# A change to a kernel

A Trainium2 kernel in Tile. Each change is traced through the code before it is run; then its result is given, and at the end why.

## The inputs

From the reference program:

~~~python
D_MODEL = 1024
BATCH = 1
SEQ = 512
DEPTH = 2
GRID_W = 64
CTX_LEN = 256
MLA_HEADS = 4
MLA_Q_RANK = 256
MLA_KV_RANK = 128
MLA_NOPE = 128
MLA_ROPE = 64
MLA_V = 128
MLA_SCALE = (MLA_NOPE + MLA_ROPE) ** -0.5
Q_BLOCK = 128
ROPE_BASE = 10000.0
ML_HEADS = 4
ML_DH = 64
ML_W = ML_HEADS * ML_DH
ML_CHUNK = 128
LRU_W = 256
LRU_BLOCKS = 4
LRU_BD = LRU_W // LRU_BLOCKS
CONV_W = 4
CONV_LEFT = 2
LRU_C = 8.0
D_FF = 4 * D_MODEL
EPS = 1e-6
MLA_IN = MLA_Q_RANK + MLA_KV_RANK + MLA_ROPE
ML_IN = 4 * ML_W + 4 * ML_HEADS
LRU_IN = 2 * LRU_W
D_IN = MLA_IN + ML_IN + LRU_IN
MIX_W = MLA_HEADS * MLA_V + ML_W + LRU_W
kernel_name = "hymba_style_mla_mlstm_rglru_diffusion_trunk"
_drawn_inputs = setup_inputs
def setup_inputs(seed: int = 0) -> dict:
    key = jax.random.key(seed)
    ks = jax.random.split(key, 24)
    L = DEPTH
    nrm = lambda k, shape, s: jax.random.normal(k, shape, jnp.float32) * s
    gk = jax.random.split(ks[11], 4)
    f_bias = jnp.linspace(3.0, 6.0, ML_HEADS, dtype=jnp.float32)
    ml_gate_bias = jnp.concatenate([
        nrm(gk[0], (L, ML_HEADS), 0.1),
        f_bias + nrm(gk[1], (L, ML_HEADS), 0.1),
        nrm(gk[2], (L, ML_HEADS), 0.1),
        f_bias + nrm(gk[3], (L, ML_HEADS), 0.1)], axis=-1)
    a0 = jax.random.uniform(ks[18], (L, 2, LRU_W), jnp.float32, minval=0.9, maxval=0.999)
    return {
        "x": nrm(ks[0], (BATCH, SEQ, D_MODEL), 1.0),
        "c": nrm(ks[1], (BATCH, D_MODEL), 1.0),
        "ctx": nrm(ks[2], (BATCH, CTX_LEN, D_MODEL), 1.0),
        "c_ctx": nrm(ks[3], (D_MODEL,), 1.0),
        "w_mod": nrm(ks[4], (L, D_MODEL, 6 * D_MODEL), 0.5 * D_MODEL ** -0.5),
        "b_mod": nrm(ks[5], (L, 6 * D_MODEL), 0.02),
        "w_in": nrm(ks[6], (L, D_MODEL, D_IN), D_MODEL ** -0.5),
        "mla_g_q": 1.0 + nrm(ks[7], (L, MLA_Q_RANK), 0.1),
        "mla_w_uq": nrm(ks[8], (L, MLA_Q_RANK, MLA_HEADS * (MLA_NOPE + MLA_ROPE)), MLA_Q_RANK ** -0.5),
        "mla_g_kv": 1.0 + nrm(ks[9], (L, MLA_KV_RANK), 0.1),
        "mla_w_ukv": nrm(ks[10], (L, MLA_KV_RANK, MLA_HEADS * (MLA_NOPE + MLA_V)), MLA_KV_RANK ** -0.5),
        "ml_gate_bias": ml_gate_bias,
        "lru_conv_w": nrm(ks[12], (L, CONV_W, LRU_W), CONV_W ** -0.5),
        "lru_conv_b": nrm(ks[13], (L, LRU_W), 0.02),
        "lru_w_a": nrm(ks[14], (L, 2, LRU_BLOCKS, LRU_BD, LRU_BD), LRU_BD ** -0.5),
        "lru_b_a": nrm(ks[15], (L, 2, LRU_W), 0.02),
        "lru_w_x": nrm(ks[16], (L, 2, LRU_BLOCKS, LRU_BD, LRU_BD), LRU_BD ** -0.5),
        "lru_b_x": nrm(ks[17], (L, 2, LRU_W), 0.02),
        "lru_lam": jnp.log(a0) - jnp.log1p(-a0),
        "w_out": nrm(ks[19], (L, MIX_W, D_MODEL), MIX_W ** -0.5),
        "w_ff1": nrm(ks[20], (L, D_MODEL, D_FF), D_MODEL ** -0.5),
        "w_ff2": nrm(ks[21], (L, D_FF, D_MODEL), D_FF ** -0.5),
        "final_g": 1.0 + nrm(ks[22], (D_MODEL,), 0.1),
    }
def setup_inputs(seed=0):
    import zlib
    import numpy as np
    out = dict(_drawn_inputs(seed))
    spreads = {}
    factors = {'mla_g_q': 8.0, 'mla_g_kv': 6.301, 'lru_conv_b': 4.437, 'lru_b_a': 31.519, 'lru_b_x': 8.0}
    for name, (base, spread) in spreads.items():
        noise = np.random.default_rng([zlib.crc32(name.encode()), seed]).standard_normal(out[name].shape)
        drawn = base * np.exp(spread * noise) if base else spread * noise
        out[name] = __import__('jax').numpy.asarray(drawn.astype(out[name].dtype))
    for name, factor in factors.items():
        out[name] = (out[name] * factor).astype(out[name].dtype)
    return out
~~~

## The kernel

This version passes the check below. Parts that the changes do not touch are left out, as marked.

~~~python
from contextlib import ExitStack
import numpy as np
import concourse.bass as bass
import concourse.tile as tile
from concourse import mybir
from concourse._compat import with_exitstack
F32 = mybir.dt.float32
F32R = mybir.dt.float32r
I32 = mybir.dt.int32
AF = mybir.ActivationFunctionType
OP = mybir.AluOpType
AX = mybir.AxisListType
PSUM = bass.MemoryType.PSUM
L = 2
D = 1024
NK = 8
SEQ = 512
CTX = 256
T = CTX + SEQ
NB = T // 128
NF = 32
FB = 4
NMR = 5
EPS = 1e-6
H = 4
NOPE = 128
ROPE = 64
VD = 128
QR = 256
KVR = 128
SCALE = (NOPE + ROPE) ** -0.5
DH = 64
GRID_W = 64
NEG = -1e30
COL_CONVW, COL_CONVB, COL_BA, COL_BX, COL_LAM = 0, 8, 10, 14, 18
COL_GQ, COL_GKV, COL_GB, COL_BMOD = 22, 24, 25, 26
NCOL_L = 74
COL_FG = L * NCOL_L
COL_C = COL_FG + 8
NCOLS = COL_C + 16
CST_ID, CST_COS, CST_SIN, CST_MASK = 0, 128, 128 + SEQ, 128 + 2 * SEQ
NCST = 1408
BOTH = [(0, CTX), (CTX, T)]
LAT = [(CTX, T)]
HALVES = [(CTX, CTX + SEQ // 2), (CTX + SEQ // 2, T)]
PO = 1024 - T
@with_exitstack
def trunk_kernel(ctx, tc, ins, out, dbg=None):
    nc = tc.nc
    dma = nc.sync.dma_start
    act = nc.scalar.activation
    V = nc.vector
    mm = nc.tensor.matmul
    const = ctx.enter_context(tc.tile_pool(name="const", bufs=1))
    wp = ctx.enter_context(tc.tile_pool(name="wp", bufs=3))
    sl = ctx.enter_context(tc.tile_pool(name="sl", bufs=1))
    sp = ctx.enter_context(tc.tile_pool(name="sp", bufs=2))
    pp = ctx.enter_context(tc.tile_pool(name="pp", bufs=1, space=PSUM))
    dp = ctx.enter_context(tc.tile_pool(name="dp", bufs=1, space=bass.MemoryType.DRAM))
    gdma = nc.gpsimd.dma_start
    SLOTS = {"u": 16, "z": 16, "lx": 4, "ls": 4, "aw": 3}
    SB = 3120
    def slot(tag, name, dt=F32, shape=None):
        return view(sl.tile([128, SB // 4], dt, tag=tag, bufs=SLOTS[tag], name=name), shape)
    def view(t, shape):
        if shape is None:
            return t[:, :T]
        n = int(np.prod(shape))
        names = "abcd"[:len(shape)]
        return t[:, :n].rearrange(f"p ({' '.join(names)}) -> p {' '.join(names)}",
                                  **{c: v for c, v in zip(names[1:], shape[1:])})
    def ps2(name="p2"):
        return pp.tile([128, 1024], F32, tag="p2", bufs=3, name=name)
    def ps1(name="p1"):
        return pp.tile([128, 512], F32, tag="p1", bufs=2, name=name)
    def dump(key, ap):
        if dbg is not None and key in dbg:
            dma(dbg[key], ap)
    ident = const.tile([128, 128], F32, name="ident")
    dma(ident, ins["cst"][:, CST_ID:CST_ID + 128])
    cols = const.tile([128, NCOLS], F32, name="cols")
    dma(cols, ins["cols"])
    x = [const.tile([128, T], F32, name=f"x{k}") for k in range(NK)]
    cst = const.tile([128, NCST - 128], F32, name="cst")
    cosT, sinT = cst[:, 0:SEQ], cst[:, SEQ:2 * SEQ]
    mask = cst[:, 2 * SEQ:2 * SEQ + 256].rearrange("p (d t) -> p d t", d=2)
    ones = const.tile([128, 1], F32, name="ones")
    nc.any.memset(ones, 1.0)
    nhalf = const.tile([128, 24], F32, name="nhalf")
    nc.any.memset(nhalf, -0.5)
    fold = const.tile([128, 2], F32, name="fold")
    V.reduce_sum(fold, ident.rearrange("p (j r) -> p r j", j=4)[:, 0:2], axis=AX.X)
    def col(l, c):
        return cols[:, l * NCOL_L + c:l * NCOL_L + c + 1]
    def run(g):
        for _ in g:
            pass
    def chain(*gens):
        for g in gens:
            yield from g
    def until(cond):
        while not cond():
            yield 0.3
    def slow(g, f):
        for c in g:
            yield f * c
    def weave(*gens):
        at = [[0.0, i, g] for i, g in enumerate(gens)]
        while any(e[2] is not filler for e in at):
            e = min(at)
            c = next(e[2], None)
            if c is None:
                at.remove(e)
            else:
                e[0] += c
                yield c
    def split_raw(src, shape):
        raw = wp.tile(shape, F32, tag="raw", bufs=3, name="raw")
        dma(raw, src)
        hi = wp.tile(shape, F32R, tag="whi", name="whi")
        lo = wp.tile(shape, F32R, tag="wlo", name="wlo")
        nc.scalar.copy(hi, raw)
        V.tensor_tensor(lo, raw, hi.bitcast(F32), op=OP.subtract)
        return hi, lo
    def split_act(src, a, b, tag, name, shape=None, tag2=None):
        hi = slot(tag, name + "h", F32R, shape)
        lo = slot(tag2 or tag, name + "l", F32R, shape)
        h, w = (hi[:, a:b], lo[:, a:b]) if shape is None else (hi, lo)
        nc.scalar.copy(h, src)
        V.tensor_tensor(w, src, h.bitcast(F32), op=OP.subtract)
        return hi, lo
    PASSES = ((0, 0), (0, 1), (1, 0))
    def mm3(dst, w, r, first, last):
        for i, (a, b) in enumerate(PASSES):
            mm(dst, w[a], r[b], start=first and i == 0, stop=last and i == 2)
    def dense(ps, wk, rk, segs, M=128):
        n = len(wk)
        for k in range(n):
            for i, (a, b) in enumerate(PASSES):
                for t0, t1 in segs:
                    mm(ps[:M, PO + t0:PO + t1], wk[k][a], rk[k][b][:, t0:t1],
                       start=(k == 0 and i == 0), stop=(k == n - 1 and i == 2))
            yield 1e-3 * (segs[-1][1] - segs[0][0]) * 1.3
    def rsqrt(v, n):
        y = sp.tile([128, 24], F32, tag="rsq", bufs=2, name="rsq")[:, :n]
        nc.gpsimd.tensor_tensor(y, v, nhalf[:, :n], op=OP.pow)
        return y
    class Norm:
        def __init__(self, segs, n, name):
            self.segs, self.n, self.name = segs, n, name
            self.acc = None
        def add(self, c, segs=None):
            a, e = (segs or self.segs)[0][0], (segs or self.segs)[-1][1]
            if self.acc is None:
                self.acc, self.has = slot("z", self.name + "acc"), set()
            if a not in self.has:
                self.has.add(a)
                act(self.acc[:, a:e], c[:, a:e], AF.Square)
            else:
                sq = slot("aw", self.name + "sq")
                act(sq[:, a:e], c[:, a:e], AF.Square)
                V.tensor_tensor(self.acc[:, a:e], self.acc[:, a:e], sq[:, a:e], op=OP.add)
        def columns(self, seg, out=None):
            a, e = seg
            nb = (e - a) // 128
            ps = ps1("nps")
            for i in range(nb):
                mm(ps[:, i:i + 1], self.acc[:, a + 128 * i:a + 128 * i + 128], ones, start=True, stop=True)
            v = sp.tile([128, 24], F32, tag="rsv", bufs=2, name="rsv")
            V.tensor_scalar(v[:, :nb], ps[:, :nb], 1.0 / self.n, EPS, op0=OP.mult, op1=OP.add)
            return ps, rsqrt(v[:, :nb], nb)
        def rinv(self, seg):
            ps, y = self.columns(seg)
            for i in range((seg[1] - seg[0]) // 128):
                mm(ps[:, 128 * i:128 * i + 128], y[:, i:i + 1].to_broadcast([128, 128]), ident, start=True, stop=True)
            return ps[:, :seg[1] - seg[0]]
    cs = const.tile([128, NK, 32], F32, name="cs")
    nc.any.memset(cs, 0.0)
    act(cs[:, :, 0:2], cols[:, COL_C:COL_C + 16].rearrange("p (k r) -> p k r", r=2), AF.Silu)
    modv = [const.tile([128, 6, NK, 2], F32, name=f"mod{l}") for l in range(L)]
    def mod_vec(l, v, pace):
        ps = ps1("modp")
        for k in range(NK):
            w = wp.tile([128, D], F32, tag="raw", bufs=3, name="modw")
            dma(w, ins["w_mod"][k * 128:(k + 1) * 128, v * D:(v + 1) * D])
            for j in range(4):
                mm(ps[32 * j:32 * j + 32, :256], cs[:, k, :], w[:, 256 * j:256 * j + 256],
                   start=(k == 0), stop=(k == NK - 1))
            if k < NK - 1:
                yield pace
        st = sp.tile([128, 256], F32, tag="vw", bufs=2, name="modst")
        V.tensor_copy(st, ps[:, :256])
        pt = ps1("modt")
        for hh in range(2):
            nc.tensor.transpose(pt[:, 128 * hh:128 * hh + 128], st[:, 128 * hh:128 * hh + 128], ident)
        b0 = l * NCOL_L + COL_BMOD + v * NK
        for hh in range(2):
            o = modv[l][:, v].rearrange("p (j e) r -> p e j r", e=2)[:, hh]
            i0 = pt[:, 128 * hh:128 * hh + 128].rearrange("p (j r) -> p j r", j=4)[:, :, 0:2]
            i1 = cols[:, b0:b0 + NK].rearrange("p (j e) -> p e j", e=2)[:, hh].unsqueeze(2).to_broadcast([128, 4, 2])
            V.tensor_tensor(o, i0, i1, op=OP.add)
        if v in (1, 4):
            V.tensor_scalar(modv[l][:, v], modv[l][:, v], 1.0, None, op0=OP.add)
        yield pace
    def mod_rows():
        cb = [[slot("z", "cb", shape=[512]) for _ in range(2)] for _ in range(2)]
        for r in range(2):
            ps = ps2("cbp")
            for k in range(NK):
                mm(ps[:, 128 * k:128 * k + 128], cs[:, k, r:r + 1].to_broadcast([128, 128]), ident, start=True, stop=True)
            for i in range(2):
                nc.scalar.copy(cb[r][i], ps[:, 512 * i:512 * i + 512])
        return cb, slot("z", "modjunk", shape=[512])
    def mod_dot(l, v, pace, rows):
        cb, junk = rows
        acc = sp.tile([128, NK, 2, 2], F32, tag="modacc", bufs=1, name="modacc")
        for m in range(NK):
            w = wp.tile([128, D], F32, tag="raw", bufs=3, name="modw")
            dma(w, ins["w_modT"][6 * l + v - NMR, m])
            for r in range(2):
                for i in range(2):
                    V.scalar_tensor_tensor(junk, w[:, 512 * i:512 * i + 512], 1.0, cb[r][i], op0=OP.mult, op1=OP.mult,
                                           accum_out=acc[:, m, i, r:r + 1])
            yield pace
        o = modv[l][:, v]
        V.tensor_tensor(o, acc[:, :, 0], acc[:, :, 1], op=OP.add)
        b0 = l * NCOL_L + COL_BMOD + v * NK
        V.tensor_tensor(o, o, cols[:, b0:b0 + NK].unsqueeze(2).to_broadcast([128, NK, 2]), op=OP.add)
        if v in (1, 4):
            V.tensor_scalar(o, o, 1.0, None, op0=OP.add)
        yield pace
    def mod_load(l, v, j, tags):
        ws = []
        for i, tag in enumerate(tags):
            w = slot(tag, "modw", shape=[2, 256])
            dma(w, ins["w_mod"][256 * i:256 * i + 256, v * D + 256 * j:v * D + 256 * j + 256]
                .rearrange("(k p) c -> p k c", p=128))
            ws.append(w)
        return ws
    def mod_block(l, v, j, ws):
        ps = ps1("modp")
        for k in range(NK):
            mm(ps[32 * (k % 4):32 * (k % 4) + 32, :256], cs[:, k, :], ws[k // 2][:, k % 2], start=(k < 4), stop=(k >= 4))
        st = sp.tile([128, 256], F32, tag="vw", bufs=2, name="modst")
        V.tensor_copy(st, ps[:, :256])
        pt = ps1("modt")
        b0 = l * NCOL_L + COL_BMOD + v * NK + 2 * j
        for hh in range(2):
            mm(pt[:, 2 * hh:2 * hh + 2], st[:, 128 * hh:128 * hh + 128], fold, start=True, stop=True)
        V.tensor_tensor(modv[l][:, v, 2 * j:2 * j + 2], pt[:, 0:4].rearrange("p (h r) -> p h r", r=2),
                        cols[:, b0:b0 + 2].unsqueeze(2).to_broadcast([128, 2, 2]), op=OP.add)
        if v in (1, 4):
            V.tensor_scalar(modv[l][:, v, 2 * j:2 * j + 2], modv[l][:, v, 2 * j:2 * j + 2], 1.0, None, op0=OP.add)
    def cond(seg):
        return 1 if seg[0] == 0 else 0
    def new_u():
        return [(slot("u", "uh", F32R), slot("u", "ul", F32R)) for _ in range(NK)]
    def modulated(l, v, segs, norm):
        u = new_u()
        for s in segs:
            modulate(l, v, s, norm.rinv(s), range(NK), u)
        return u
    def modulate(l, v, s, rinv, chunks, u):
        r, Q = cond(s), slice(*s)
        for k in chunks:
            xn = slot("aw", "xn")
            scale, shift = [modv[l][:, v + i, k, r:r + 1] for i in (1, 0)]
            V.scalar_tensor_tensor(xn[:, Q], x[k][:, Q], scale, rinv, op0=OP.mult, op1=OP.mult)
            hi, lo = u[k]
            act(hi[:, Q], xn[:, Q], AF.Identity, bias=shift)
            V.scalar_tensor_tensor(lo[:, Q], xn[:, Q], shift, hi[:, Q].bitcast(F32), op0=OP.add, op1=OP.subtract)
    def gated_add(l, v, m, ps, segs):
        for s in segs:
            r = cond(s)
            V.scalar_tensor_tensor(x[m][:, s[0]:s[1]], ps[:, PO + s[0]:PO + s[1]],
                                   modv[l][:, v, m, r:r + 1], x[m][:, s[0]:s[1]],
                                   op0=OP.mult, op1=OP.add)
    def wchunks(hl):
        return [(hl[0][:, k], hl[1][:, k]) for k in range(NK)]
    def out_proj(l, part, y, sweeps, norm=None):
        for segs in sweeps:
            for mp in range(NK // 2):
                w = split_raw(ins["w_outc"][l, part, mp], [128, 2, 4, 128])
                for mi in range(2):
                    m = 2 * mp + mi
                    ps = ps2("outp")
                    yield from dense(ps, [(w[0][:, mi, i], w[1][:, mi, i]) for i in range(4)], y, segs)
                    gated_add(l, 2, m, ps, segs)
                    if norm is not None:
                        norm.add(x[m], segs)
    class First:
        def __init__(self, wks, rk, Ms):
            self.wks, self.rk, self.Ms = wks, rk, Ms
            self.ps = [ps2("first") for _ in wks]
        def step(self, s, k):
            for ps, wk, M in zip(self.ps, self.wks, self.Ms):
                for i, (a, b) in enumerate(PASSES):
                    mm(ps[:M, PO + s[0]:PO + s[1]], wk[k][a][:, :M], self.rk[k][b][:, s[0]:s[1]],
                       start=(k == 0 and i == 0), stop=(k == NK - 1 and i == 2))
    def in_chunk(l, u, c, segs, got, M=128):
        w = wchunks(split_raw(ins["w_inc"][l, c], [128, NK, 128]))
        ps = ps2("inp")
        yield from dense(ps, [(a[:, :M], b[:, :M]) for a, b in w], u, segs, M)
        got(ps)
    def in_gates(l, u, z):
        z["kg"] = slot("z", "kg")
        z["spare"] = [slot("lx", "xp", shape=[SB // 4]) for _ in range(2)]
        z["xb"] = [t[:, :T + 6] for t in z["spare"]]
        for xp in z["xb"]:
            nc.any.memset(xp[:, 0:2], 0.0)
            nc.any.memset(xp[:, CTX + 2:CTX + 5], 0.0)
            nc.any.memset(xp[:, T + 5:T + 6], 0.0)
        w = [wchunks(split_raw(ins["w_inc"][l, c], [128, NK, 128])) for c in range(3)]
        first = First(w, u, [80, 128, 128])
        yield first
        act(z["kg"][:80], first.ps[0][:80, PO:], AF.Identity, bias=col(l, COL_GB)[:80])
        for xp, ps in zip(z["xb"], first.ps[1:]):
            nc.scalar.copy(xp[:, 2:2 + CTX], ps[:, PO:PO + CTX])
            nc.scalar.copy(xp[:, CTX + 5:T + 5], ps[:, PO + CTX:])
    def in_kvq(l, u, z, t0):
        z["kt"] = [slot("z", "kt", shape=[NB, 128]) for _ in range(2)]
        z["vt"] = [slot("z", "vt", shape=[NB, 2, DH + 1]) for _ in range(2)]
        for t in z["vt"]:
            nc.any.memset(t[:, :, :, DH:DH + 1], 1.0)
        for half in range(2):
            ws = [split_raw(ins["w_inkv"][l, half, i], [128, 4, 256]) for i in range(2)]
            for b in range(NB):
                ps = ps2("kvp")
                for k in range(NK):
                    w = ws[k // 4]
# ... lines 331 to 335 left out
                for p in range(2):
                    pv = ps[:, 128 * p:128 * p + 128]
                    if half == 0:
                        nc.scalar.copy(z["kt"][p][:, b], pv)
                    else:
                        nc.scalar.copy(z["vt"][p][:, b, :, 0:DH], pv.rearrange("p (h d) -> p h d", h=2))
        z["q"] = [slot("z", "mlq") for _ in range(2)]
        for c in range(2):
            yield from in_chunk(l, u, 3 + c, BOTH if t0 == 0 else LAT,
                                lambda ps: act(z["q"][c][:, t0:], ps[:, PO + t0:], AF.Copy, scale=DH ** -0.5))
    def in_mla(l, u, z, t0):
        lat = BOTH if t0 == 0 else LAT
        z["ckv"] = slot("z", "ckv")
        def got_kv(ps):
            nc.scalar.copy(z["ckv"], ps[:, PO:])
            norm = Norm(BOTH, KVR, "ckvn")
            norm.add(z["ckv"])
            for s in BOTH:
                V.scalar_tensor_tensor(z["ckv"][:, s[0]:s[1]], z["ckv"][:, s[0]:s[1]], col(l, COL_GKV), norm.rinv(s),
                                       op0=OP.mult, op1=OP.mult)
# ... lines 356 to 358 left out
        for c in range(2):
            def got(ps):
                norm.add(ps[:, PO:])
                g = col(l, COL_GQ + c)
                hi, lo = slot("z", "cqh", F32R), slot("z", "cql", F32R)
                act(hi[:, t0:], ps[:, PO + t0:], AF.Copy, scale=g)
                V.scalar_tensor_tensor(lo[:, t0:], ps[:, PO + t0:], g, hi[:, t0:].bitcast(F32),
                                       op0=OP.mult, op1=OP.subtract)
                z["cq"].append((hi, lo))
            yield from in_chunk(l, u, 10 + c, lat, got)
        qs = sp.tile([128, 2, NB], F32, tag="qsc", bufs=1, name="qsc")
# ... lines 370 to 376 left out
    def in_outgates(l, u, z, t0):
# ... lines 378 to 380 left out
        for c in range(2):
            yield from in_chunk(l, u, 7 + c, lat,
                                lambda ps: act(z["o"][c][:, t0:], ps[:, PO + t0:], AF.Tanh, scale=0.5))
        for c in range(2):
            def got(ps):
                g = slot("aw", "gelu")
                act(g[:, t0:], ps[:, PO + t0:], AF.Gelu_apprx_tanh)
                V.tensor_tensor(z["gb"][c][:, t0:], z["gb"][c][:, t0:], g[:, t0:], op=OP.mult)
                dump(f"yC{c}.{l}", z["gb"][c])
            yield from in_chunk(l, u, 5 + c, lat, got)
    def lru(l, z, t0):
        wl = wp.tile([128, 2, 2, 2, 128], F32, tag="raw", bufs=3, name="lruw")
        dma(wl, ins["w_lru"][l])
        lam = cols[:, l * NCOL_L + COL_LAM:l * NCOL_L + COL_LAM + 4]
        t = sp.tile([128, 6, 4], F32, tag="lrus", bufs=1, name="lrus")
        V.tensor_scalar(t[:, 0], lam, -1.0, None, op0=OP.mult)
        V.tensor_tensor(t[:, 1], t[:, 0], lam, op=OP.max)
        act(t[:, 1], t[:, 1], AF.Exp, scale=-1.0)
        V.tensor_scalar(t[:, 2], t[:, 1], 2.0, None, op0=OP.add)
        V.reciprocal(t[:, 2], t[:, 2])
# ... lines 401 to 410 left out
        hb = sp.tile([128, 8], F32, tag="lrub", bufs=1, name="lrub")
# ... lines 412 to 414 left out
        for c in range(2):
            xp = z["xb"][c]
            xst = slot("lx", "xs", shape=[SB // 4])
            z["spare"].append(xst)
            xs = xst[:, :T]
            w = [col(l, COL_CONVW + 4 * c + j) for j in range(4)]
# ... lines 421 to 428 left out
            for d in range(2):
                for g in range(2):
                    ps = ps2("lrup")
                    for a, b in BOTH:
                        mm(ps[:, PO + a:PO + b], wl[:, g, d, c], xs[:, a:b], start=True, stop=True)
# ... lines 434 to 473 left out
    R = 36
    MY = (1.2, 1.2, 1.0, 1.0)
    def ml_gates(l, z):
        kg = z["kg"]
        def row(tag, name, init=False):
            t = slot(tag, name)[:R]
            if init:
                nc.any.memset(t, 0.0)
            return t
# ... lines 483 to 491 left out
        V.scalar_tensor_tensor(lf, fg, 0.0, lf, op0=OP.min, op1=OP.subtract)
# ... lines 493 to 514 left out
        V.tensor_tensor(r, bb, m, op=OP.subtract)
# ... lines 516 to 526 left out
        P = slice(0, 4)
        V.tensor_copy(w2[P, 0:128], r[P, 0:128])
        V.tensor_tensor(c3(w2[P, 128:]), c3(r[P, 128:]), bc(m[P, 127:T - 1:128], NB - 1), op=OP.add)
        P = slice(32, 36)
# ... lines 531 to 546 left out
        wold = sp.tile([128, 2, 2, NB], F32, tag="wold", bufs=1, name="wold")
# ... lines 548 to 557 left out
        rd = dp.tile([2, 4, T], F32, name=f"r{l}")
# ... lines 559 to 562 left out
    def mlstm(l, z, t0):
        b0 = t0 // 128
        r, colt, wold = z["r"], z["colt"], z["wold"]
        def ccol(i, off, d, h, b):
            c = off + 32 * d + h
            return colt[i][:, b, c:c + 1]
# ... lines 569 to 578 left out
        C = [view(t, [2, NB, DH + 1]) for t in z["spare"][4:6]]
        for i in range(NB - 1):
            for d in range(2):
                b, nb = order[d][i], order[d][i + 1]
                vw = sp.tile([128, H, DH + 1], F32, tag="vw", bufs=2, name="vw")
# ... lines 584 to 604 left out
        B = slice(b0, NB)
# ... lines 606 to 609 left out
        def weights(h, d, w):
            w["w"] = wT = slot("aw", "wT")
            gdma(wT[:, t0:], r[d, h:h + 1, t0:].to_broadcast([128, T - t0]))
            for b in range(b0, NB):
                V.scalar_tensor_tensor(wT[:, 128 * b:128 * b + 128], wT[:, 128 * b:128 * b + 128], ccol(0, 0, d, h, b),
                                       mask[:, d], op0=OP.add, op1=OP.add)
            act(wT[:, t0:], wT[:, t0:], AF.Exp)
        def scores(h):
            p, hp = h // 2, slice(64 * (h % 2), 64 * (h % 2) + 64)
            sT[h] = ps2("sT")
            for b in range(b0, NB):
                bs = slice(128 * b, 128 * b + 128)
                mm(sT[h][:, PO + 128 * b:PO + 128 * b + 128], kT[p][hp, bs], z["q"][p][hp, bs], start=True, stop=True)
        def products(h, d, w):
            p, j = h // 2, h % 2
            hp, wT = slice(64 * j, 64 * j + 64), w["w"]
            w["pi"], w["pn"] = ps1("pi"), ps1("pn")
            for b in range(b0, NB):
                if b != order[d][0]:
                    mm(w["pi"][:, 65 * b:65 * b + 65], z["q"][p][hp, 128 * b:128 * b + 128], C[d][hp, p, b],
                       start=True, stop=True)
            for b in range(b0, NB):
                mm(w["pn"][:, 65 * b:65 * b + 65], wT[:, 128 * b:128 * b + 128], z["vt"][p][:, b, j], start=True, stop=True)
        def output(h, d, w):
            p, j = h // 2, h % 2
            pi, pn, first = w["pi"], w["pn"], order[d][0]
            nd = sp.tile([128, NB, DH + 1], F32, tag="nd", bufs=2, name="nd")
# ... lines 637 to 642 left out
            den = sp.tile([128, NB, 1], F32, tag="den", bufs=2, name="den")
# ... lines 644 to 646 left out
            V.reciprocal(den[:, B], den[:, B])
            rb = den[:, B].to_broadcast([128, nbl, DH])
            if d == 0:
                V.tensor_tensor(hsum[p][:, B, j], nd[:, B, 0:DH], rb, op=OP.mult)
# ... lines 651 to 669 left out
        ms = sp.tile([128, 1, NB, H], F32, tag="hms", bufs=1, name="hms")
        for p in range(2):
            sq = slot("aw", "hsq", shape=[NB, 2, DH])
            act(sq[:, B], hsum[p][:, B], AF.Square)
            V.reduce_sum(ms[:, 0, B, 2 * p:2 * p + 2], sq[:, B], axis=AX.X)
        V.tensor_scalar(ms[:, 0, B], ms[:, 0, B], 4.0 / DH, 4.0 * EPS, op0=OP.mult, op1=OP.add)
        ri = rsqrt(ms[:, 0, B].rearrange("p b h -> p (b h)"), nbl * H).rearrange("p (b h) -> p b h", h=H)
        yield 1.5
        for h in range(H):
            p, j = h // 2, h % 2
            V.tensor_tensor(hsum[p][:, B, j], hsum[p][:, B, j],
                            ri[:, :, h:h + 1].to_broadcast([128, nbl, DH]), op=OP.mult)
            yield 0.4
        for c in range(2):
            pt = ps2("hT")
            for b in range(b0, NB):
                nc.tensor.transpose(pt[:, PO + 128 * b:PO + 128 * b + 128],
                                    hsum[c][:, b].rearrange("p h d -> p (h d)"), ident)
            V.scalar_tensor_tensor(z["o"][c][:, t0:], z["o"][c][:, t0:], 1.0, pt[:, PO + t0:], op0=OP.add, op1=OP.mult)
            dump(f"yB{c}.{l}", z["o"][c])
            yield 1.3
        z["spare"].clear()
    def wsl(w, a):
        return w[0][:, a:a + 128], w[1][:, a:a + 128]
    def mla_keys(l, z):
        kr, sw = [view(t, None) for t in z["spare"][6:8]]
        kg = z["kg"]
        for g in range(2):
            gdma(kr[64 * g:64 * g + 64], kg[0:64])
        for g in range(4):
            gdma(sw[32 * g:32 * g + 32, CTX:], kg[32 * (1 - g % 2):32 * (1 - g % 2) + 32, CTX:])
        z["krsw"] = kr, sw
    def mla_queries(l, z, t0):
        lat = BOTH if t0 == 0 else LAT
        wr = split_raw(ins["w_uqr"][l], [128, 1024])
        wn = split_raw(ins["w_uqn"][l], [128, 1024])
        wuk = split_raw(ins["w_uk"][l], [128, 512])
        z["qr"], z["qk"], qn = [], [], {}
        def rotary(p):
            x0, x1 = ps2("qrp"), ps2("qrp")
            yield from dense(x0, [wsl(wr, 256 * c + 128 * p) for c in range(2)], z["cq"], lat)
            yield from dense(x1, [wsl(wr, 512 + 256 * c + 128 * p) for c in range(2)], z["cq"], LAT)
            xr, sw = slot("aw", "xr"), slot("aw", "sw")
            if t0 == 0:
                nc.scalar.copy(xr[:, :CTX], x0[:, PO:PO + CTX])
            V.tensor_tensor(sw[:, CTX:], x1[:, PO + CTX:], sinT, op=OP.mult)
            V.tensor_tensor(xr[:, CTX:], x0[:, PO + CTX:], cosT, op=OP.mult)
            V.tensor_tensor(xr[:, CTX:], xr[:, CTX:], sw[:, CTX:], op=OP.add)
            for j in range(2):
                a, b = slice(64 * j, 64 * j + 64), slice(64 - 64 * j, 128 - 64 * j)
                t = slot("u", "qr", F32R)
                nc.scalar.copy(t[a, t0:], xr[a, t0:])
                V.tensor_tensor(t[b, t0:], xr[a, t0:], t[a, t0:].bitcast(F32), op=OP.subtract)
                z["qr"].append(t)
        def nope(h):
            ps = ps2("qnp")
            yield from dense(ps, [wsl(wn, 512 * c + 128 * h) for c in range(2)], z["cq"], lat)
            qn[h] = split_act(ps[:, PO + t0:], t0, T, "u", "qn")
        def latent(h):
            ps = ps2("qkp")
            yield from dense(ps, [wsl(wuk, 128 * h)], [qn.pop(h)], lat)
            z["qk"].append(split_act(ps[:, PO + t0:], t0, T, "uuzz"[h], "qk"))
        def tokens():
            pt = ps2("ckvT")
            for b in range(NB):
                nc.tensor.transpose(pt[:, PO + 128 * b:PO + 128 * b + 128], z["ckv"][:, 128 * b:128 * b + 128], ident)
            z["ckvT"] = split_act(pt[:, PO:], 0, T, "u", "ckvT")
            z["ckvn"] = split_act(z["ckv"], 0, T, "u", "ckv")
            yield 1.0
        def keys():
            kr, sw = z["krsw"]
            V.tensor_tensor(sw[:, CTX:], sw[:, CTX:], sinT, op=OP.mult)
            V.tensor_tensor(kr[:, CTX:], kr[:, CTX:], cosT, op=OP.mult)
            V.tensor_tensor(kr[:, CTX:], kr[:, CTX:], sw[:, CTX:], op=OP.add)
            z["kr"] = split_act(kr, 0, T, "z", "krhl")
            dump(f"kr.{l}", kr)
            yield 1.0
        yield from chain(nope(0), rotary(0), latent(0), nope(1), tokens(), rotary(1), latent(1), nope(2), keys(),
                         nope(3), latent(2), latent(3))
    def attention(l, z, t0):
        lat = BOTH if t0 == 0 else LAT
        ckv, ckvT, kr = z["ckvn"], z["ckvT"], z["kr"]
        raw = wp.tile([128, 512], F32, tag="raw", bufs=3, name="raw")
        dma(raw, ins["w_uv"][l])
        wuv = split_act(raw, 0, 512, "u", "wuv")
        z["yA"] = []
        def scores(b):
# ... lines 757 to 759 left out
            S = ps2("S")
            for i, (wa, ra) in enumerate(PASSES):
                for a, e in ks:
                    mm(S[:, PO + a:PO + e], z["qk"][h][wa][:, qs], ckv[ra][:, a:e], start=(i == 0), stop=False)
            for a, e in ks:
                mm(S[:, PO + a:PO + e], z["qr"][h][:, qs], kr[0][:, a:e], start=False, stop=False)
            for a, e in ks:
                mm(S[:, PO + a:PO + e], z["qr"][h][hp, qs], kr[1][hp, a:e], start=False, stop=True)
            Sv = S[:, PO:PO + nkey]
            mx = sp.tile([128, 4], F32, tag="mx", bufs=4, name="mx")
            V.reduce_max(mx[:, 0:1], Sv, axis=AX.X)
            V.tensor_tensor(mx[:, 1:2], mx[:, 0:1], z["qsc"][:, 1, qb:qb + 1], op=OP.mult)
            pr = slot("aw", "pr")
            act(pr[:, :nkey], Sv, AF.Exp, scale=z["qsc"][:, 0, qb:qb + 1], bias=mx[:, 1:2], accum_out=mx[:, 2:3])
            V.reciprocal(mx[:, 3:4], mx[:, 2:3])
            V.tensor_scalar(pr[:, :nkey], pr[:, :nkey], mx[:, 3:4], None, op0=OP.mult)
            b["pr"] = pr
        def transpose(b):
            nkb, qi, pr = b["nkey"] // 128, b["qi"], b["pr"]
            if qi == 0:
                b["g"]["pT"] = [(slot("lx", "pTh", F32R, [3, 256]), slot("ls", "pTl", F32R, [3, 256]))
                                for _ in range((nkb + 2) // 3)]
            pt = ps2("pT")
            for k in range(nkb):
                nc.tensor.transpose(pt[:, PO + 128 * k:PO + 128 * k + 128], pr[:, 128 * k:128 * k + 128], ident)
            ptv = pt[:, PO:PO + 128 * nkb].rearrange("p (b q) -> p b q", q=128)
            for i, (th, tl) in enumerate(b["g"]["pT"]):
                n = min(3, nkb - 3 * i)
                oh = th[:, :n, 128 * qi:128 * qi + 128]
                nc.scalar.copy(oh, ptv[:, 3 * i:3 * i + n])
                V.tensor_tensor(tl[:, :n, 128 * qi:128 * qi + 128], ptv[:, 3 * i:3 * i + n], oh.bitcast(F32),
                                op=OP.subtract)
        def values(b):
# ... lines 793 to 797 left out
            for k in range(nkb):
                pT = g["pT"][k // 3]
                mm3(py[:, :256], wsl(ckvT, 128 * k), (pT[0][:, k % 3], pT[1][:, k % 3]), k == 0, k == nkb - 1)
            nc.scalar.copy(ol[0][:, g0:g0 + 256], py[:, :256])
            V.tensor_tensor(ol[1][:, g0:g0 + 256], py[:, :256], ol[0][:, g0:g0 + 256].bitcast(F32), op=OP.subtract)
            if b["last"]:
                ps = ps2("yA")
                run(dense(ps, [wsl(wuv, VD * b["h"])], [ol], lat))
                z["yA"].append(split_act(ps[:, PO + t0:], t0, T, "zuuz"[b["h"]], "yA"))
        blocks = []
        for h in range(H):
            head = {}
            for s0, s1 in lat:
                for g0 in range(s0, s1, 256):
                    g = {"g0": g0}
                    for qi in range(2):
                        q0 = g0 + 128 * qi
                        blocks.append({"h": h, "hp": slice(64 * (h % 2), 64 * (h % 2) + 64), "qs": slice(q0, q0 + 128),
                                       "nkey": CTX if s0 == 0 else T, "g": g, "qi": qi, "head": head,
                                       "last": q0 + 128 == T})
        n = len(blocks)
        for i in range(n + 2):
            if i < n:
                scores(blocks[i])
                yield 2.0 * blocks[i]["nkey"] / T
            yield from until(lambda: not z["spare"])
            if 0 <= i - 1 < n:
                transpose(blocks[i - 1])
                yield 1.2 * blocks[i - 1]["nkey"] / T
            if 0 <= i - 2 < n and blocks[i - 2]["qi"] == 1:
                values(blocks[i - 2])
                yield 1.9 * blocks[i - 2]["nkey"] / T + blocks[i - 2]["last"]
    def mlp(l, segs, sweeps, u, norm):
        t0 = segs[0][0]
        flat = [s for sw in sweeps for s in sw]
        def act2(f, ps):
            t = slot("aw", "hrelu")
            act(t[:, t0:], ps[:, PO + t0:], AF.Relu)
            act(t[:, t0:], t[:, t0:], AF.Square)
            hi = slot("z", "hh", F32R)
            lo = slot("lx" if f % 2 else "ls", "hl", F32R)
            V.tensor_copy(hi[:, t0:], t[:, t0:])
            V.tensor_tensor(lo[:, t0:], t[:, t0:], hi[:, t0:].bitcast(F32), op=OP.subtract)
            return hi, lo
        def ff1(f):
            hs = []
            if f == 0:
                first = First([wchunks(split_raw(ins["w_ff1c"][l, i], [128, NK, 128])) for i in range(3)], u, [128] * 3)
                for s in flat:
                    for k in range(NK):
                        first.step(s, k)
                hs = [act2(f, ps) for ps in first.ps]
            for i in range(len(hs), FB):
                w = wchunks(split_raw(ins["w_ff1c"][l, f * FB + i], [128, NK, 128]))
                ps = ps2("ff1")
                yield from dense(ps, w, u, segs)
                hs.append(act2(f, ps))
            h[f] = hs
        def ff2(f):
            for sg in sweeps if f == NF // FB - 1 else [segs]:
                for mp in range(NK // 2):
                    w = split_raw(ins["w_ff2c"][l, f, mp], [128, 2, FB, 128])
                    for mi in range(2):
                        m = 2 * mp + mi
                        ps = ps2("ff2")
                        yield from dense(ps, [(w[0][:, mi, i], w[1][:, mi, i]) for i in range(FB)], h[f], sg)
                        gated_add(l, 5, m, ps, sg)
                        if f == NF // FB - 1:
                            norm.add(x[m], sg)
        h = {}
        yield from ff1(0)
        for f in range(1, NF // FB):
            yield from ff1(f)
            yield from ff2(f - 1)
            del h[f - 1]
        yield from ff2(NF // FB - 1)
    tags = iter(["z"] * 13 + ["ls"] * 4 + ["lx"] * 2 + ["z"] * 13)
    mod_loads = lambda j: [mod_load(0, v, j, [next(tags) for _ in range(4)]) for v in range(2)]
    mod_blocks = lambda j: [mod_block(0, v, j, modw[j][v]) for v in range(2)]
    modw = {0: mod_loads(0)}
    mod_blocks(0)
    norm = Norm(BOTH, D, "n1")
    for k in range(NK):
        dma(x[k][:, :CTX], ins["ctxT"][:, k])
        dma(x[k][:, CTX:], ins["xT"][:, k])
        norm.add(x[k])
    filler = None
    for l in range(L):
        last = l == L - 1
# ... lines 887 to 890 left out
        if l == 0:
# ... lines 892 to 896 left out
            for s in BOTH:
                nc.scalar.copy(rinv[:, s[0]:s[1]], norm.rinv(s))
            for j in range(4):
                for s in BOTH:
                    modulate(l, 0, s, rinv[:, s[0]:s[1]], (2 * j, 2 * j + 1), u)
                if j < 2:
                    modw[j + 2] = mod_loads(j + 2)
                if j < 3:
                    mod_blocks(j + 1)
                for k in (2 * j, 2 * j + 1):
                    for s in BOTH:
                        first.step(s, k)
            dma(cst, ins["cst"][:, 128:])
        else:
            u = modulated(l, 0, BOTH, norm)
            g = in_gates(l, u, z)
            first = next(g)
            for s in BOTH:
                for k in range(NK):
                    first.step(s, k)
        run(g)
        filler = chain(*[mod_vec(0, v, 2.2) for v in range(2, 5)]) if l == 0 else None
        side = [filler] if filler else []
        run(weave(in_kvq(l, u, z, t0), ml_gates(l, z), lru(l, z, t0), *side))
        run(chain(*side))
        def ybc():
            y = [split_act(t[:, t0:], t0, T, tg, "yBC") for t, tg in zip(z["o"] + z["gb"], "zzzz")]
            yield from out_proj(l, 1, y, [segs])
        run(weave(chain(in_mla(l, u, z, t0), in_outgates(l, u, z, t0), mla_queries(l, z, t0), attention(l, z, t0)),
                  chain(mlstm(l, z, t0), until(lambda: "yA" in z), slow(ybc(), 3.0))))
        norm = Norm(segs, D, "n2")
        run(out_proj(l, 0, z["yA"], sweeps, norm))
        dump(f"xmid{l}", x[0])
        u = modulated(l, 3, [s for sw in sweeps for s in sw], norm)
        norm = Norm(segs, D, "n1")
        if l == 0:
            rows = mod_rows()
            filler = chain(mod_dot(0, 5, 5.0, rows), *[mod_dot(1, v, 8.0, rows) for v in range(6)])
        else:
            filler = None
        side = [filler] if filler else []
        run(weave(mlp(l, segs, sweeps, u, norm), *side))
        run(chain(*side))
        dump(f"xend{l}", x[0])
    for s in HALVES:
        rinv = norm.rinv(s)
        for k in range(NK):
            o = slot("aw", "o")
            V.scalar_tensor_tensor(o[:, s[0]:s[1]], x[k][:, s[0]:s[1]], cols[:, COL_FG + k:COL_FG + k + 1],
                                   rinv, op0=OP.mult, op1=OP.mult)
            dma(out[:, k, s[0] - CTX:s[1] - CTX], o[:, s[0]:s[1]])
def _layout(i):
    f = np.float32
    A = np.ascontiguousarray
    a = {}
    a["xT"] = A(i["x"][0].T.reshape(NK, 128, SEQ).transpose(1, 0, 2))
    a["ctxT"] = A(i["ctx"][0].T.reshape(NK, 128, CTX).transpose(1, 0, 2))
    wm = i["w_mod"].reshape(L, D, 6, D)
    a["w_mod"] = A(wm[0, :, :NMR].reshape(D, NMR * D))
    a["w_modT"] = A(wm.transpose(0, 2, 3, 1).reshape(L * 6, NK, 128, D)[NMR:])
    w = i["w_in"]
    cq, ckv, kr = w[:, :, :256], w[:, :, 256:384], w[:, :, 384:448]
    mq, mk, mv, mo, mg = (w[:, :, 448:704], w[:, :, 704:960], w[:, :, 960:1216], w[:, :, 1216:1472],
                          w[:, :, 1472:1488])
    xb, gb = w[:, :, 1488:1744], w[:, :, 1744:2000]
    pad = np.zeros((L, D, 48), f)
    g = np.concatenate([kr, mg, pad, xb, mq, gb, mo, ckv, cq], axis=2)
    a["w_inc"] = A(g.reshape(L, NK, 128, 12, 128).transpose(0, 3, 2, 1, 4))
    kv = np.stack([mk, mv], axis=1)
    a["w_inkv"] = A(kv.reshape(L, 2, 2, 4, 128, 256).transpose(0, 1, 2, 4, 3, 5))
    a["w_outc"] = A(i["w_out"].reshape(L, 2, 4, 128, NK // 2, 2, 128).transpose(0, 1, 4, 3, 5, 2, 6))
    a["w_ff1c"] = A(i["w_ff1"].reshape(L, NK, 128, NF, 128).transpose(0, 3, 2, 1, 4))
    a["w_ff2c"] = A(i["w_ff2"].reshape(L, NF // FB, FB, 128, NK // 2, 2, 128).transpose(0, 1, 4, 3, 5, 2, 6))
    uq = i["mla_w_uq"].reshape(L, 2, 128, H, NOPE + ROPE)
    rows = lambda w: w.reshape(L, 2, 128, -1).transpose(0, 2, 1, 3).reshape(L, 128, -1)
    a["w_uqn"] = A(rows(uq[..., :NOPE]))
    ukv = i["mla_w_ukv"].reshape(L, KVR, H, NOPE + VD)
    ukT = ukv[..., :NOPE].transpose(0, 3, 2, 1).reshape(L, NOPE, H * KVR)
    a["w_uk"] = A(ukT)
    ur = uq[..., NOPE:]
    us = np.concatenate([ur[..., ROPE // 2:], ur[..., :ROPE // 2]], axis=-1)
    a["w_uqr"] = A(np.concatenate([rows(ur), rows(us)], axis=-1))
    a["w_uv"] = A(ukv[..., NOPE:]).reshape(L, KVR, H * VD)
    wl = np.zeros((L, 128, 2, 2, 2, 128), f)
    for gi, nm in enumerate(("lru_w_a", "lru_w_x")):
        for d in range(2):
            for b in range(4):
                o = 64 * (b % 2)
                wl[:, o:o + 64, gi, d, b // 2, o:o + 64] = i[nm][:, d, b]
    a["w_lru"] = wl
    c = np.zeros((128, NCOLS), f)
    for l in range(L):
        o = l * NCOL_L
        c[:, o + COL_CONVW:o + COL_CONVW + 8] = i["lru_conv_w"][l].reshape(4, 2, 128).transpose(2, 1, 0).reshape(128, 8)
        c[:, o + COL_CONVB:o + COL_CONVB + 2] = i["lru_conv_b"][l].reshape(2, 128).T
        for nm, cc in (("lru_b_a", COL_BA), ("lru_b_x", COL_BX), ("lru_lam", COL_LAM)):
            c[:, o + cc:o + cc + 4] = i[nm][l].reshape(4, 128).T
        c[:, o + COL_GQ:o + COL_GQ + 2] = i["mla_g_q"][l].reshape(2, 128).T
        c[:, o + COL_GKV] = i["mla_g_kv"][l]
        c[64:80, o + COL_GB] = i["ml_gate_bias"][l]
        c[:, o + COL_BMOD:o + COL_BMOD + 48] = i["b_mod"][l].reshape(48, 128).T
    c[:, COL_FG:COL_FG + 8] = i["final_g"].reshape(8, 128).T
    cc = np.stack([i["c"][0].reshape(8, 128).T, i["c_ctx"].reshape(8, 128).T], axis=-1)
    c[:, COL_C:COL_C + 16] = cc.reshape(128, 16)
    a["cols"] = c
    k = np.zeros((128, NCST), f)
    k[:, CST_ID:CST_ID + 128] = np.eye(128)
    half = ROPE // 2
    fr = (1.0 / (f(10000.0) ** (np.arange(0, half, 2, dtype=f) / f(half)))).astype(f)
    t = np.arange(SEQ)
    ang = np.concatenate([(t // GRID_W).astype(f)[:, None] * fr, (t % GRID_W).astype(f)[:, None] * fr], axis=1)
    co, si = np.cos(ang).astype(f).T, np.sin(ang).astype(f).T
    k[:, CST_COS:CST_COS + SEQ] = np.tile(co, (4, 1))
    k[:, CST_SIN:CST_SIN + SEQ] = np.concatenate([-si, si, -si, si], axis=0)
    s = np.arange(128)
    k[:, CST_MASK:CST_MASK + 128] = np.where(s[:, None] > s[None, :], NEG, 0)
    k[:, CST_MASK + 128:CST_MASK + 256] = np.where(s[:, None] < s[None, :], NEG, 0)
    a["cst"] = k
    return a
def kernel(**inputs):
    import concourse.bacc as bacc
    from concourse.bass_utils import run_bass_kernel_spmd
    arrays = _layout({k: np.asarray(v) for k, v in inputs.items()})
    nc = bacc.Bacc("TRN2", target_bir_lowering=False, num_devices=1)
    aps = {k: nc.dram_tensor(f"in_{k}", v.shape, mybir.dt.from_np(v.dtype), kind="ExternalInput").ap()
           for k, v in arrays.items()}
    out = nc.dram_tensor("out_T", (128, NK, SEQ), F32, kind="ExternalOutput").ap()
    with tile.TileContext(nc) as tc:
        trunk_kernel(tc, aps, out)
    r = run_bass_kernel_spmd(nc, [{f"in_{k}": v for k, v in arrays.items()}], core_ids=[0])
    o = np.asarray(r.results[0]["out_T"])
    return np.ascontiguousarray(o.transpose(1, 0, 2).reshape(D, SEQ).T)[None]
~~~

## The check

Each version is built for the chip and then run in the instruction-level simulator with its race detector on. The run must end, and the outputs must be finite and agree with the reference within bounds. A version can fail by a data race, a semaphore race, a deadlock, NaN or inf, wrong values, a read of memory that it has not written, or a refusal by the build. The simulator fills memory that was never written with NaN and refuses most reads of bytes that still belong to an earlier tile. Tile gives a tile its slot at its first write; tiles of one tag take their slots in the order in which the code first writes them, while other ready work may be reordered; a deadlock over slots is found when the kernel is built.

## Change 1, to the kernel above

~~~diff
--- before.py
+++ after.py
@@ -202,24 +202,24 @@
         if v in (1, 4):
             V.tensor_scalar(modv[l][:, v], modv[l][:, v], 1.0, None, op0=OP.add)
         yield pace
-    def mod_rows():
-        cb = [[slot("z", "cb", shape=[512]) for _ in range(2)] for _ in range(2)]
+    def mod_rows(rows):
         for r in range(2):
-            ps = ps2("cbp")
-            for k in range(NK):
-                mm(ps[:, 128 * k:128 * k + 128], cs[:, k, r:r + 1].to_broadcast([128, 128]), ident, start=True, stop=True)
             for i in range(2):
-                nc.scalar.copy(cb[r][i], ps[:, 512 * i:512 * i + 512])
-        return cb, slot("z", "modjunk", shape=[512])
+                c = slot("z", "cb", shape=[512])
+                dma(c, ins["crow"][r:r + 1, 512 * i:512 * i + 512].to_broadcast([128, 512]))
+                act(c, c, AF.Silu)
+                rows.append(c)
+        rows.append(slot("z", "modjunk", shape=[512]))
+        yield 1.0
     def mod_dot(l, v, pace, rows):
-        cb, junk = rows
+        junk = rows[4]
         acc = sp.tile([128, NK, 2, 2], F32, tag="modacc", bufs=1, name="modacc")
         for m in range(NK):
             w = wp.tile([128, D], F32, tag="raw", bufs=3, name="modw")
             dma(w, ins["w_modT"][6 * l + v - NMR, m])
             for r in range(2):
                 for i in range(2):
-                    V.scalar_tensor_tensor(junk, w[:, 512 * i:512 * i + 512], 1.0, cb[r][i], op0=OP.mult, op1=OP.mult,
+                    V.scalar_tensor_tensor(junk, w[:, 512 * i:512 * i + 512], 1.0, rows[2 * r + i], op0=OP.mult, op1=OP.mult,
                                            accum_out=acc[:, m, i, r:r + 1])
             yield pace
         o = modv[l][:, v]
@@ -846,6 +846,7 @@
                 for s in flat:
                     for k in range(NK):
                         first.step(s, k)
+                        yield 4e-3 * (s[1] - s[0])
                 hs = [act2(f, ps) for ps in first.ps]
             for i in range(len(hs), FB):
                 w = wchunks(split_raw(ins["w_ff1c"][l, f * FB + i], [128, NK, 128]))
@@ -930,8 +931,8 @@
         u = modulated(l, 3, [s for sw in sweeps for s in sw], norm)
         norm = Norm(segs, D, "n1")
         if l == 0:
-            rows = mod_rows()
-            filler = chain(mod_dot(0, 5, 5.0, rows), *[mod_dot(1, v, 8.0, rows) for v in range(6)])
+            rows = []
+            filler = chain(mod_rows(rows), mod_dot(0, 5, 6.0, rows), *[mod_dot(1, v, 8.0, rows) for v in range(6)])
         else:
             filler = None
         side = [filler] if filler else []
@@ -999,6 +1000,7 @@
     cc = np.stack([i["c"][0].reshape(8, 128).T, i["c_ctx"].reshape(8, 128).T], axis=-1)
     c[:, COL_C:COL_C + 16] = cc.reshape(128, 16)
     a["cols"] = c
+    a["crow"] = np.stack([i["c"][0], i["c_ctx"]])
     k = np.zeros((128, NCST), f)
     k[:, CST_ID:CST_ID + 128] = np.eye(128)
     half = ROPE // 2
~~~

### Trace

**Step 1. The hunks.**
- `mod_rows(rows)` becomes a generator. It drops a `p2` PSUM tile, 16 matmuls and 4 ACT copies. It adds 4 DMAs from `ins["crow"]` into tag `z`, 4 in-place Silu activations, and appends to a list.
- `mod_dot` takes `junk = rows[4]` and `rows[2 * r + i]`.
- `ff1(0)` gains a yield after every `first.step`, while three `p2` tiles are held.
- The call site passes an empty list, chains `mod_rows` ahead of the dots, and changes the first pace from 5.0 to 6.0.
- `_layout` adds `crow`.

**Step 2. `crow` and the new DMA.** `np.stack([i["c"][0], i["c_ctx"]])` has shapes (1024,) and (1024,), so `crow` is (2, 1024) float32. `kernel` declares a DRAM input for every key of `arrays`, so `ins["crow"]` exists before use. The slice `[r:r + 1, 512 * i:512 * i + 512]` is [1, 512]. For r=1, i=1 it is row 1, columns 512 to 1023, in bounds. The destination is `slot("z", "cb", shape=[512])`: 512 of the 780 floats in a slot, [128, 512]. A zero-step source is allowed: the Trainium skill's DMA page says a source may repeat, and only repeated destination elements are unsafe. Source and destination are both F32, so there is no cast and the SP queue is permitted. `weights` makes the same kind of DRAM broadcast with `to_broadcast([128, T - t0])`. The operand is legal.

**Step 3. Do the new rows hold the same numbers?** The old matmul used lhsT = `cs[:, k, r]` broadcast to 128 columns and rhs = `ident`, so column 128k+n of every partition received `cs[n, k, r]`. `cs` is Silu of `cols`, whose layout is `reshape(8, 128).T`: element n of chunk k is index 128k+n of c (r=0) or c_ctx (r=1). The new row has Silu of `crow[r, 128k+n]`. Index and row order agree. Append order is (0,0), (0,1), (1,0), (1,1), junk, so `2 * r + i` gives 0, 1, 2, 3 and junk sits at 4. The values match.

**Step 4. `act(c, c, AF.Silu)`.** One SBUF operand is both input and output, elementwise with the same pattern. ACT reads what the DMA wrote. Tile sees both accesses to the tile and places the DMA wait, and the later VectorE reads wait on ACT. Silu is already used for `cs`. No unwritten bytes are read, since all 512 columns come from the DMA.

**Step 5. Is `rows[4]` there when it is read?** `mod_dot(...)` arguments are evaluated early, but a generator body runs only on its first `next`. `chain` exhausts `mod_rows` first. After the `yield 1.0` resumes, `mod_rows` ends, and only then does `junk = rows[4]` run, with five entries. The `rows` lambda in `_layout` is another scope.

**Step 6. Does anything take a fourth `p2` slot while `First` holds three?** `first.step` opens three `p2` tiles (`bufs=3`) and now gives control away between steps. Under the old `mod_rows`, `ps2("cbp")` in that gap would have needed a fourth. The new `mod_rows` and `mod_dot` write no PSUM at all: only DMA, ACT and VectorE into SBUF. The three tiles are emptied by `act2(f, ps)` after the loop, and the next `ps2("ff1")` comes after that. The suspicion is closed by the absence of any `ps` in the filler.

**Step 7. PSUM accumulation across the yields.** With s=(0,256), PO=256, columns are 256:512, bank 0 of the tile. With s=(256,768), columns are 512:1024, bank 1. Matmuls k=0..7 with three passes each carry `start` only at k=0, i=0. No other matmul enters these tiles during the yields. If the final layer splits LAT into halves, both halves share bank 1, but s is the outer loop, so the first half is complete before the second's `start` clears the bits.

**Step 8. Is `modv[0][:, 5]` written before `gated_add(l, 5, ...)` is traced?** This is where the emission order moved, so the weave is counted. Layer 0 must process all 768 tokens, as layer 1 reads both spans.
- Filler: `mod_rows` is emitted after the first step and puts the clock at 1. `mod_dot` emits m=0 at 1, m=1 at 7, m=4 at 25, m=7 at 43; the final adds come at 49.
- mlp: the steps cost 8 × 4e-3 × 768 = 24.6. The remaining chunk is 8 × 0.998 = 8.0, reaching 32.6. `ff1(1)` adds 4 × 8.0, reaching 64.5. `ff2(0)` runs 4 dense yields, so its first `gated_add` is at about 68.5.

49 is below 68.5, and `min(at)` always advances the generator with the lower clock. The adds into `modv[l][:, v]` are traced first, with about 19 units of margin. A middle trip: at mlp clock 40, the filler has emitted m=0..6 and no consumer exists yet.

**Step 9. Layer 1's vectors.** `modv[1]` is first read in `modulated(1, 0, ...)`, after `run(chain(*side))` drains whatever remains. In layer 1 `filler` is `None`, `weave` has one generator, and `e[2] is not filler` holds until that generator is removed. The extra yields are harmless.

**Step 10. Tag `z`, 16 slots.** Five row tiles are first written after the first step and before any `hh`, since `act2` follows the loop. Earlier `z` tiles (`yA`, the `yBC` splits, the n2 accumulator) have their last readers in `out_proj` and `modulated`, all traced before `mlp`. Then 5 rows + 4 `hh` of f + 4 of f-1 + 1 n1 accumulator = 14. No cycle appears.

**Step 11. Tag `raw`, 3 slots.** Three `split_raw` tiles come first; m=0..3 of `mod_dot` follow during the steps; then the fourth chunk's raw. A `mod_dot` tile is released by VectorE instructions that need only the rows. The fourth chunk's raw is held until a `whi` slot frees, which needs `First`'s matmuls to finish; those need `u` and the earlier weights, not any later raw tile. Every wait points to earlier traced work.

**Step 12. The sync queue.** The `crow` DMAs may hold the SP sequencer until `z` slots free. The releasing readers need weights whose DMAs are traced earlier, so nothing behind the held DMA is needed to free it.

**Step 13. Weighing.** Lines left out in `attention` and `mlstm` do not touch the new accesses; the hidden lines that set `segs` and `sweeps` affect the spans in step 7 and the clock in step 8, where the margin is wide if layer 0 processes all 768 tokens. The riskiest new access is the `gated_add` read of `modv[0][:, 5]`, closed by the 49 versus 68.5 count; next is the yield under three held `p2` tiles, closed by the removal of `ps2("cbp")`. No fault was found, so the forecast is that the version passes.

Verdict before the run: it passes the check (chance of passing: 92 in 100).

### Result

The version passed the check.

## Why change 1 passed

A near version read memory that it had not written, or went out of bounds:

~~~text
RuntimeError: Attempt to read data for sbuf tensor mod0_94 (id: 21) accessed memory that's uninitialized
~~~

From that version to this one:

~~~diff
--- before.py
+++ after.py
@@ -847,4 +847,5 @@
                     for k in range(NK):
                         first.step(s, k)
+                        yield 4e-3 * (s[1] - s[0])
                 hs = [act2(f, ps) for ps in first.ps]
             for i in range(len(hs), FB):
~~~

It holds because `modv[0][:, 5]` is written in trace order before `gated_add(l, 5, m, ps, sg)` reads it. The code sets that order: `weave` always advances the generator with the smallest clock. It is a planned order by yielded costs, with no explicit guard such as `until`.

The writer's clock: `mod_rows` yields 1.0, then `mod_dot(0, 5, 6.0, rows)` yields eight times 6.0, so its final adds are emitted at 49. The reader's clock: the added `yield 4e-3 * (s[1] - s[0])` gives 8.19 for 256 tokens and 16.38 for 512, together 24.58. The fourth chunk adds 7.99, `ff1(1)` 31.95 and the first `dense` of `ff2(0)` 3.99, reaching 68.51 (24.576 + 44 × 0.9984).

The near version lacks only that yield. Its reader arrives at 43.93, before 49, and the simulator reports uninitialized `mod0_94`; the named tensor is the `mod0` tile, and the slice is its vector 5, because the two versions differ only inside `mlp`, where `gated_add(l, 5, m, ps, sg)` is the only reader of `mod0`.

The earlier kernel also had no yield there, but pace 5.0 with no `mod_rows` step put the adds at 40, ahead of 43.93. The slower pace 6.0 and the extra 1.0 use up that margin, and the new yield restores it. The 768-token span for layer 0 rests partly on left-out lines.

The trace in hindsight. Step 8 decided it: it compared 49 with 68.5 at the right pair of lines, and recounting gives 49 and 68.51. The one slip in the steps is a count in step 1: the old loop over `r` took two `p2` tiles, not one, and nothing rests on it. Step 8 did not count the case without the yield, 43.93, so it did not show that the yield itself is the protection. Step 13 leaned on left-out lines for `segs` and `sweeps`. The pass settles at the build the doubts over `rows[4]`, the three held `p2` tiles and the slots of `z` and `raw`; it settles nothing about a run on the chip.

To carry over. When a change alters a filler's pace or start in a cost-driven interleave, add up both clocks to the first consumer of what the filler writes, because here only that sum puts the write before the read.
